# A change to a kernel

A Trainium2 kernel in raw Bass for eight cores. Each change is traced through the code before it is run; then its result is given, and at the end why.

## The inputs

From the reference program:

~~~python
D_MODEL = 1024
BATCH = 8
SEQ = 2048
DEPTH = 4
DEC_BATCH = 128
DEC_SEQ = 8
PAST_LEN = 16384
PAGE_SIZE = 128
E_MIX = 2 * D_MODEL
HEAD_DIM = 128
W_A = 6 * HEAD_DIM
W_B = 4 * HEAD_DIM
W_C = E_MIX - W_A - W_B
N_HEADS_A = W_A // HEAD_DIM
CHUNK = 128
POOL_WINDOWS = (2, 4, 8, 16)
N_POOL_GROUPS = len(POOL_WINDOWS)
POOL_GW = W_B // N_POOL_GROUPS
POOL_BUF = max(POOL_WINDOWS) - 1
CONV_W = 3
CONV_BUF = CONV_W - 1
EPS = 1e-6
IN_WIDTHS = (W_A, W_A, W_A, W_B, W_B, W_C, W_C, W_C, W_C)
IN_TOTAL = sum(IN_WIDTHS)
IN_SPLITS = tuple(int(s) for s in np.cumsum(IN_WIDTHS)[:-1])
kernel_name = "hymba_style_gmlp_pool_shortconv_decode_step"
def setup_inputs(seed: int = 0) -> dict:
    key = jax.random.key(seed)
    ks = jax.random.split(key, 16)
    f = jnp.float32
    nrm = lambda k, s: jax.random.normal(k, s, dtype=f)
    return {
        "x_prompt": nrm(ks[0], (BATCH, SEQ, D_MODEL)),
        "x_sample": nrm(ks[1], (DEC_BATCH, DEC_SEQ, D_MODEL)),
        "state_pool": nrm(ks[2], (DEPTH, DEC_BATCH, POOL_BUF, W_B)),
        "state_conv": nrm(ks[3], (DEPTH, DEC_BATCH, CONV_BUF, W_C)) * 0.5,
        "pre_norm_g": 1.0 + 0.05 * nrm(ks[4], (DEPTH, D_MODEL)),
        "w_in": nrm(ks[5], (DEPTH, D_MODEL, IN_TOTAL)) * D_MODEL ** -0.5,
        "v_norm_g": 1.0 + 0.05 * nrm(ks[6], (DEPTH, W_A)),
        "w_spatial": nrm(ks[7], (DEPTH, N_HEADS_A, CHUNK, CHUNK)) * CHUNK ** -0.5,
        "b_spatial": 1.0 + 0.1 * nrm(ks[8], (DEPTH, N_HEADS_A, CHUNK)),
        "w_pool_group": nrm(ks[9], (DEPTH, N_POOL_GROUPS, POOL_GW, POOL_GW)) * POOL_GW ** -0.5,
        "pool_scale": 1.0 + 0.1 * nrm(ks[10], (DEPTH, W_B)),
        "conv_w": nrm(ks[11], (DEPTH, CONV_W, W_C)) * CONV_W ** -0.5,
        "w_out": nrm(ks[12], (DEPTH, E_MIX, D_MODEL)) * E_MIX ** -0.5,
        "post_norm_g": 1.0 + 0.05 * nrm(ks[13], (DEPTH, D_MODEL)),
    }
~~~

## The kernel

This version passes the check below. Parts that the changes do not touch are left out, as marked.

~~~python
import numpy as np
from contextlib import ExitStack
import concourse.bass as bass
import concourse.mybir as mybir
from concourse.bass_utils import run_bass_kernel_spmd
F32 = mybir.dt.float32
BF16 = mybir.dt.bfloat16
AF = mybir.ActivationFunctionType
ALU = mybir.AluOpType
DEPTH = 4
D = 1024
SEQ = 2048
# ... lines 13 to 15 left out
WA, WB, WC = 768, 512, 768
# ... lines 17 to 21 left out
NT = 17
NTOK = NT * 128
CHUNKS = [(0, 512), (512, 512), (1024, 512), (1536, 512), (2048, 128)]
# ... lines 25 to 27 left out
NAR = 12
NHB = 3
NSTAT = 16
PW = 16 + 512
CW = 2 + 1024
def tile_columns():
    cols = []
    for h in range(6):
        cols += [("za", h, OFF_ZA + h * 128), ("u", h, OFF_U + h * 128)]
    for c in range(6):
        cols += [("cg", c, OFF_CG + c * 128), ("xc", c, OFF_XC + c * 128),
                 ("zc", c, OFF_ZC + c * 128), ("bg", c, OFF_BG + c * 128)]
    for gi in GI_ORDER:
        cols += [("p", gi, OFF_P + gi * 128), ("zb", gi, OFF_ZB + gi * 128)]
    return cols
# ... lines 43 to 57 left out
def plan_first():
# ... lines 59 to 67 left out
    for j in range(NT):
# ... lines 69 to 84 left out
        if j < KOUT:
# ... lines 86 to 88 left out
            last = ("mk", j, 7)
        else:
            pre = ("mk", KOUT - 1, 7) if j == KOUT else ("mm", j - 1)
            step(("mm", j), {"PE": 2.6}, [ready] + old + [(pre, 0.0)], j + 1.0, land_w[7])
            last = ("mm", j)
        step(("vs", j), {"ACT": 1.0}, [(last, 0.1)], j + 1.2)
        step(("vr", j), {"POOL": 1.1}, [(("vs", j), 0.0)], j + 1.2)
        step(("vn", j), {"DVE": 1.02}, [(("vr", j), 0.1)], j + 1.3)
    while steps:
        best = None
        for name, (engs, deps, lead, t0) in steps.items():
            if any(d in steps for d, _ in deps):
                continue
            if name[0] == "sq" and name[1] and ("sq", name[1] - 1) in steps:
                continue
# ... lines 104 to 139 left out
def emit(q, fn, reads=(), writes=(), dsem=None, extra=()):
    deps = {}
    def add(tok):
# ... lines 143 to 150 left out
    for r in reads:
        add(r.w)
    for w in writes:
        add(w.w)
        for tok in w.r.values():
            add(tok)
    for tok in extra:
        add(tok)
    for k, (s, v) in deps.items():
        if q.is_pe and s is q.sem:
            continue
        if q.waited.get(k, 0) >= v:
            continue
# ... lines 164 to 182 left out
def build_nc():
    nc = bass.Bass("TRN2", target_bir_lowering=False, dynamic_dma_scratch_size=8192)
    def din(name, shape):
        return nc.dram_tensor(name, list(shape), F32, kind="ExternalInput").ap()
    def dout(name, shape):
        return nc.dram_tensor(name, list(shape), F32, kind="ExternalOutput").ap()
    x_in = din("x_in", [NT, 128, D])
    sp_in = din("sp_in", [DEPTH, 128, 4 * SB * 23])
    sc_in = din("sc_in", [DEPTH, 128, 6 * SB * 10])
    rows0 = din("rows0", [1, D + WA])
    pre_g = din("pre_g", [DEPTH, 128, D])
    post_g = din("post_g", [DEPTH, 128, D])
# ... lines 195 to 203 left out
    w_out = din("w_out", [DEPTH, 2048, D])
    cstb_d = din("cstb", [128, 256])
    fac_d = din("fac", [128, 64])
    y_o = dout("y_o", [NT, 128, D])
# ... lines 208 to 212 left out
    x_mid = nc.dram_tensor("x_mid", [NT, 128, D], F32, kind="Internal").ap()
    with ExitStack() as es:
        E = es.enter_context
        def sb(name, shape, dt):
            return E(nc.sbuf_tensor("sb_" + name, list(shape), dt))
        PE = Q(nc.tensor, E(nc.semaphore("s_pe")), is_pe=True)
        ACT = Q(nc.scalar, E(nc.semaphore("s_act")))
        DVE = Q(nc.vector, E(nc.semaphore("s_dve")))
# ... lines 221 to 227 left out
        ps = E(nc.psum_tensor("ps", [128, 4096], F32))
        bank_res = [Res() for _ in range(8)]
# ... lines 230 to 234 left out
        stats = sb("stats", [128, NSTAT], F32)
# ... lines 236 to 240 left out
        pre_bc = sb("pre_bc", [128, D], F32)
        post_bc = sb("post_bc", [128, D], F32)
        vb_bc = sb("vb_bc", [128, WA], F32)
        samp_sb = sb("samp", [128, 1536], F32)
        samp = samp_sb[:, 0:4 * SB * 23]
        pcx = sb("pcx", [128, max(2 * PW, CW)], F32)
        hbuf = sb("hbuf", [128, NHB, D], BF16)
        hT = sb("hT", [128, 8, NTOK], BF16)
        mix = sb("mix", [128, 16, NTOK], BF16)
        wout = sb("wout", [128, 16, D], BF16)
        tex = sb("tex", [128, 8, 512], BF16)
        ring = sb("ring", [128, NSLOT * 1024], BF16)
        ar = sb("ar", [128, NAR, 512], F32)
# ... lines 254 to 258 left out
        R = {n: Res() for n in (
            "cstb", "fac", "neghalf", "pscale", "convw", "wmt", "bdt", "wpg", "pre", "post", "vb",
# ... lines 261 to 263 left out
        R_hT = [Res() for _ in range(NT)]
        R_mix = [[Res() for _ in range(NCH)] for _ in range(16)]
        R_vn = [Res() for _ in range(NT)]
        R_ar = [Res() for _ in range(NAR)]
        R_stat = [Res() for _ in range(NSTAT)]
        R_xd = [Res() for _ in range(NT)]
# ... lines 270 to 274 left out
        d_c = {n: mk_dsem("d_" + n) for n in (
            "cstb", "fac", "pscale", "convw", "wmt", "bdt", "wpg", "pre", "post", "vb", "samp")}
# ... lines 277 to 280 left out
        d_hT = [mk_dsem(f"d_hT{j}") for j in range(NT)]
        d_xst = [mk_dsem(f"d_x{j}") for j in range(NT)]
        d_out = mk_dsem("d_out", True)
        st = {"bank": 0, "ar": 0, "stat": 0, "lo": 0, "lay": 0}
        def alloc_banks(n=1):
            p = st["bank"]
# ... lines 287 to 290 left out
            st["bank"] = p + n
            return p
        def alloc_ar(n=1):
            p = st["ar"]
            if p + n > NAR or p < st["lo"]:
                p = st["lo"]
            st["ar"] = p + n
# ... lines 298 to 302 left out
        def bank(b, n=512):
            return ps[:, 512 * b:512 * b + n]
# ... lines 305 to 357 left out
        def act(out, in_, func, reads, writes, scale=1.0, accum=None, extra=()):
            kw = {}
            if accum is not None:
                kw["accum_out"] = accum
            return emit(ACT, lambda a: a.activation(out=out, in_=in_, func=func, scale=scale, **kw),
                        reads=reads, writes=writes, extra=extra)
        def tt(out, in0, in1, op, reads, writes):
            return emit(DVE, lambda v: v.tensor_tensor(out=out, in0=in0, in1=in1, op=op),
                        reads=reads, writes=writes)
        def stt(out, in0, scalar, in1, op0, op1, reads, writes):
            return emit(DVE, lambda v: v.scalar_tensor_tensor(out=out, in0=in0, scalar=scalar, in1=in1,
                                                              op0=op0, op1=op1),
                        reads=reads, writes=writes)
        def sp_dma(out, in_, reads, writes, dsem):
            return emit(SP, lambda s_: s_.dma_start(out=out, in_=in_), reads=reads, writes=writes, dsem=dsem)
        def pool_dma(out, in_, writes, dsem):
            return emit(POOL, lambda g: g.dma_start(out=out, in_=in_), writes=writes, dsem=dsem)
        def rstd(si):
            col = stats[:, si:si + 1]
            emit(POOL, lambda g: g.tensor_scalar(out=col, in0=col, scalar1=EPS, scalar2=None, op0=ALU.add),
                 reads=[R_stat[si]], writes=[R_stat[si]])
            emit(POOL, lambda g: g.tensor_tensor(out=col, in0=col, in1=neghalf[:], op=ALU.pow),
                 reads=[R_stat[si], R["neghalf"]], writes=[R_stat[si]])
            return col
        def mm8(b, wa, c0, n):
            def f(pe):
                for k in range(8):
                    ins = pe.matmul(bank(b, n), lhsT=wa.ap[:, k, :], rhs=hT[:, k, c0:c0 + n],
                                    start=(k == 0), stop=(k == 7))
                return ins
            emit(PE, f, reads=[R_hT[c0 // 128 + i] for i in range(n // 128)] + wa.res, writes=[bank_res[b]])
# ... lines 389 to 391 left out
        def seq(j):
            return (j + 1) % NT
        def load_x(l, j):
            p = (seq(j) % 4) * 2
            src = x_in[j] if l == 0 else x_mid[j]
            ap = ar[:, p:p + 2, :].rearrange("p a b -> p (a b)")
            xbufs[j] = (ap, [R_ar[p], R_ar[p + 1]])
            sp_dma(ap, src, [R_xd[j]], [R_ar[p], R_ar[p + 1]], d_ar[p])
        def load_x0(j, after=()):
            s = j % XSLOTS
            if s < 4:
                ap, rr, ds = ar[:, 2 * s:2 * s + 2, :].rearrange("p a b -> p (a b)"), [R_ar[2 * s], R_ar[2 * s + 1]], d_ar[2 * s]
            else:
                k = s - 4
                ap, rr, ds = wout_f[:, k * D:(k + 1) * D], [R_wout[2 * k], R_wout[2 * k + 1]], d_x0[k]
# ... lines 407 to 410 left out
        def norm_sq(j, junk, rj):
            x, rx = xap(j)
            si = alloc_stat()
            act(junk, x, AF.Square, reads=rx, writes=[rj, R_stat[si]],
                scale=float(D) ** -0.5, accum=stats[:, si:si + 1])
            return si
        def norm_h(j, si, hb):
            x, rx = xap(j)
            stt(hbuf[:, hb, :], x, stats[:, si:si + 1], pre_bc[:], ALU.mult, ALU.mult,
                reads=rx + [R_stat[si], R["pre"]], writes=[R_hb[hb]])
        def pe_transpose(j, b):
            hb = j % NHB
            pt = ps[:, 512 * b:512 * b + 512].bitcast(BF16)
# ... lines 424 to 428 left out
        def evac_transpose(j, b, q):
            src = ps[:, 512 * b:512 * b + 512].bitcast(BF16).rearrange("p (k t) -> p k t", k=8)
            dst = hT[:, :, j * 128:(j + 1) * 128]
            if q is ACT:
                act(dst, src, AF.Copy, reads=[bank_res[b]], writes=[R_hT[j]])
# ... lines 434 to 438 left out
        def v_mm(l, j, b, ks=None):
            wv = W[l]["v"]
            br = [bank_res[b], bank_res[b + 1]]
            def vmm(pe, ks=range(8)):
                for k in ks:
                    for (c0, n, bo) in ((0, 512, 0), (512, 256, 1)):
                        ins = pe.matmul(ps[:, 512 * (b + bo):512 * (b + bo) + n],
                                        lhsT=hT[:, k, j * 128:(j + 1) * 128], rhs=wv.ap[:, k, c0:c0 + n],
                                        start=(k == 0), stop=(k == 7))
                return ins
            if j == 0 or ks:
                for k in ks or range(8):
                    emit(PE, lambda pe: vmm(pe, (k,)), reads=[R_hT[j], wv.kres[k]], writes=br)
            else:
                emit(PE, lambda pe: vmm(pe, range(8)), reads=[R_hT[j]] + wv.kres, writes=br)
        def v_sq(j, b, junk=None):
            si = alloc_stat()
            ju = 8 + j % 2
            ja, rj = junk or (ar[:, ju, :].bitcast(BF16)[:, 0:WA], R_ar[ju])
            act(ja, ps[:, 512 * b:512 * b + WA], AF.Square,
                reads=[bank_res[b], bank_res[b + 1]], writes=[rj, R_stat[si]],
                scale=float(WA) ** -0.5, accum=stats[:, si:si + 1])
            return si
        def v_ev(l, j, b, si):
            br = [bank_res[b], bank_res[b + 1]]
            vps = ps[:, 512 * b:512 * b + WA]
            rs = stats[:, si:si + 1]
            ex = toks_of(mixc_res) if j == 0 else []
            if j == NT - 1:
                sv = 10
                sap = ar[:, sv:sv + 2, :].rearrange("p a b -> p (a b)")[:, 0:WA]
                stt(sap, vps, rs, vb_bc[:], ALU.mult, ALU.mult,
                    reads=br + [R_stat[si], R["vb"]], writes=[R_ar[sv], R_ar[sv + 1]])
                sp_dma(vs_o[l], sap, [R_ar[sv], R_ar[sv + 1]], [], d_out)
                emit(DVE, lambda v: v.tensor_copy(vn[:, j, :], sap), reads=[R_ar[sv], R_ar[sv + 1]],
                     writes=[R_vn[j]])
            else:
                emit(DVE, lambda v: v.scalar_tensor_tensor(out=vn[:, j, :], in0=vps, scalar=rs, in1=vb_bc[:],
                                                           op0=ALU.mult, op1=ALU.mult),
                     reads=br + [R_stat[si], R["vb"]], writes=[R_vn[j]], extra=ex)
        def v_job(l, j):
            b = alloc_banks(2)
            v_mm(l, j, b)
            si = v_sq(j, b)
            rstd(si)
            v_ev(l, j, b, si)
# ... lines 485 to 489 left out
        def load_vb(src):
            sp_dma(vb_bc[:], src, [], [R["vb"]], d_c["vb"])
# ... lines 492 to 496 left out
        def mask_small():
            m = cstb[:, 1, :].unsqueeze(1).to_broadcast([128, 6, 128])
            tt(wmt[:], wmt[:], m, ALU.mult, [R["wmt"], R["cstb"]], [R["wmt"]])
            tt(bdt[:], bdt[:], m, ALU.mult, [R["bdt"], R["cstb"]], [R["bdt"]])
# ... lines 501 to 506 left out
        SETS = ((0, 1, 2), (5, 3, 4))
# ... lines 508 to 511 left out
        def t_in(q, i):
            (B11, r11), (B12, r12) = hblk(0, 2 * q), hblk(0, 2 * q + 1)
            (B21, r21), (B22, r22) = hblk(1, 2 * q), hblk(1, 2 * q + 1)
            T3, T2, T1, T4 = Tin[4 - 4 * q:8 - 4 * q]
            out, a, b_, op = ((T3, (B22, r22), (B12, r12), ALU.subtract), (T2, T3, (B11, r11), ALU.add),
                              (T1, (B22, r22), T2, ALU.subtract), (T4, (B21, r21), T2, ALU.subtract))[i]
            tt(out[0], a[0], b_[0], op, a[1] + b_[1], out[1])
        class Pair:
            def __init__(self, w1, w2):
# ... lines 521 to 525 left out
                self.S = []
                for _ in range(3):
# ... lines 528 to 535 left out
                    self.S.append((ap, [R_S[k]], ex))
                (s1, r1, e1), (s2, r2, e2), (s4, r4, e4) = self.S
# ... lines 538 to 540 left out
                t(s1, A21[0], A22[0], ALU.add, w2.res, r1, e1)
                t(s2, s1, A11[0], ALU.subtract, r1 + w1.res, r2, e2)
                t(s4, A12[0], s2, ALU.subtract, r2 + w1.res, r4, e4)
# ... lines 544 to 547 left out
        def prod4(lhs, lres, rhs, b, first):
            def f(pe):
                for k in range(4):
                    ins = pe.matmul(bank(b), lhsT=lhs[:, k, :], rhs=rhs[0][:, k, :], start=(first and k == 0),
# ... lines 552 to 558 left out
        def wino_flush():
            for name in ("a", "p4", "b", "u", "m", "c", "z"):
# ... lines 561 to 565 left out
        def unit(p, q, c11, c12, nxt, ex):
            X, Z, Y = SETS[un["set"]]
            un["set"] ^= 1
            T3, T2, T1, T4 = Tin[4 - 4 * q:8 - 4 * q]
            B11, B21, B22 = hblk(0, 2 * q), hblk(1, 2 * q), hblk(1, 2 * q + 1)
            (s1, r1, _), (s2, r2, _), (s4, r4, _) = p.S
            at = lambda name: [g() for g in ex.get(name, [])]
            at("0")
            p5, u1, v = alloc_ar(), alloc_ar(), alloc_ar()
            prod4(p.A11[0], p.A11[1], B11, X, True)
            act(bank(Y), bank(X), AF.Copy, reads=[bank_res[X]], writes=[bank_res[Y]])
            prod4(s1, r1, T1, Z, True)
            act(ar[:, p5, :], bank(Z), AF.Copy, reads=[bank_res[Z]], writes=[R_ar[p5]])
            at("1")
            hook("a")
            hook("p4")
            at("2")
            hook("b")
            prod4(s2, r2, T2, Y, False)
            act(ar[:, u1, :], bank(Y), AF.Copy, reads=[bank_res[Y]], writes=[R_ar[u1]])
            hook("u")
            at("3")
            prod4(s4, r4, B22, Z, False)
            tt(ar[:, u1, :], bank(Z), ar[:, u1, :], ALU.add, [bank_res[Z], R_ar[u1]], [R_ar[u1]])
            hook("m")
            at("4")
            prod4(p.A12[0], p.A12[1], B21, X, False)
            c11(bank(X), bank_res[X])
            hook("c")
            at("5")
            prod4(p.A21[0], [p.r3] + p.w2.res, T3, Y, False)
            act(ar[:, v, :], bank(Y), AF.Copy, reads=[bank_res[Y]], writes=[R_ar[v]])
            c12(ar[:, u1, :], R_ar[u1])
# ... lines 599 to 601 left out
            def m22():
                tt(ar[:, v, :], ar[:, v, :], ar[:, p5, :], ALU.add, [R_ar[v], R_ar[p5]], [R_ar[v]])
                return ar[:, v, :], R_ar[v]
            d = nxt(m22, (bank(Y), bank_res[Y]))
            d["p4"] = [lambda: prod4(p.A22[0], p.A22[1], T4, Y, False)]
            pend.append(d)
        def sx(i):
            return samp_sb[:, 960 + 128 * i:1088 + 128 * i]
        def copy_to_ar(ap, r, func):
            k = alloc_ar()
            act(ar[:, k, :], ap, func, reads=[r], writes=[R_ar[k]])
            return ar[:, k, :], R_ar[k]
# ... lines 614 to 616 left out
        def a_unit(l, h, q, p, prep, work=()):
            bb = post_bc[:, h * 128:(h + 1) * 128]
            so, ga = {}, {}
            def spatial(ci):
                c0, n = CHUNKS[ci]
                nj, j0 = n // 128, c0 // 128
                wsrc = wmt if ci < 4 else bdt
                b = spare()
                def f(pe):
                    for jj in range(nj):
                        ins = pe.matmul(ps[:, 512 * b + jj * 128:512 * b + (jj + 1) * 128],
# ... lines 628 to 632 left out
            def bias(ci, b):
                c0, n = CHUNKS[ci]
                nj = n // 128
                if ci < 4:
                    k = alloc_ar()
                    o, ro = ar[:, k, 0:n], R_ar[k]
                    bia = bb.unsqueeze(1).to_broadcast([128, nj, 128])
                    tt(o.rearrange("p (n t) -> p n t", t=128), bank(b, n).rearrange("p (n t) -> p n t", t=128),
                       bia, ALU.add, [bank_res[b], R["post"]], [ro])
                else:
                    o, ro = sx(2), R_sx[2]
                    bia = bb[:, 0:ST].unsqueeze(1).to_broadcast([128, SB, ST])
                    tt(s16(o), s16(bank(b, n)), bia, ALU.add, [bank_res[b], R["post"]], [ro])
                so[ci] = (o, ro)
            def s_za():
                b = spare()
                mm8(b, p.w1, *n4)
                act(sx(0), bank(b, 128), AF.Silu, reads=[bank_res[b]], writes=[R_sx[0]])
            def s_u():
# ... lines 652 to 654 left out
                tt(sx(1), bank(b, 128), sx(0), ALU.mult, [bank_res[b], R_sx[0]], [R_sx[1]])
            def s_fin():
                bias(4, spatial(4))
                tt(mix[:, h, 2048:2176], so[4][0], sx(1), ALU.mult, [so[4][1], R_sx[1]], [R_mix[h][4]])
# ... lines 659 to 663 left out
            def gate(i, ap, r):
                g, rg = ga[i]
                tt(g, ap, g, ALU.mult, [r, rg], [rg])
            def final(i):
                ci = 2 * q + i
                c0, n = CHUNKS[ci]
                tt(mix[:, h, c0:c0 + n], so[ci][0], ga[i][0], ALU.mult, [so[ci][1], ga[i][1]], [R_mix[h][ci]])
# ... lines 671 to 689 left out
        def a_stage(l, p, work=()):
            got = {0: p}
            st["ar"] = 0
# ... lines 693 to 706 left out
        def c_pairs(l, c, q, pa, pb, prep_a, prep_b, vn_t):
            lc = l * 6 + c
            cw = convw[:, lc * 3:lc * 3 + 3]
            X = csmp[:, c]
            rs = [R["samp"]]
            cg, xs, ys, gs = {}, {}, {}, {}
            def tap0(taps, yv, rd, ry):
                emit(ACT, lambda a_: a_.activation(out=yv, in_=taps[0], func=AF.Copy, scale=cw[:, 0:1]),
                     reads=list(rd) + [R["convw"]], writes=[ry])
            def tap(t_, taps, yv, rd, ry):
                stt(yv, taps[t_], cw[:, t_:t_ + 1], yv, ALU.mult, ALU.add, list(rd) + [R["convw"], ry], [ry])
            def staps():
                return [X[:, :, i:i + 8] for i in range(3)], s16(sx(1)), rs, R_sx[1]
            def s_cg():
                b = spare()
                mm8(b, pa.w1, *n4)
                act(sx(0), bank(b, 128), AF.Copy, reads=[bank_res[b]], writes=[R_sx[0]])
            def s_xc():
# ... lines 725 to 727 left out
                tt(X[:, :, 2:10], s16(bank(b, 128)), s16(sx(0)), ALU.mult, [bank_res[b], R_sx[0]], rs)
            def s_zc():
                b = spare()
                mm8(b, pb.w1, *n4)
                act(sx(2), bank(b, 128), AF.Silu, reads=[bank_res[b]], writes=[R_sx[2]])
            def s_bg():
# ... lines 734 to 736 left out
                tt(sx(2), bank(b, 128), sx(2), ALU.mult, [bank_res[b], R_sx[2]], [R_sx[2]])
                emit(DVE, lambda v: v.tensor_tensor(out=mix[:, 10 + c, 2048:2176], in0=sx(1), in1=sx(2), op=ALU.mult),
                     reads=[R_sx[1], R_sx[2]], writes=[R_mix[10 + c][4]], extra=vn_t)
            def cg1(ap, r):
                cg[0] = copy_to_ar(ap, r, AF.Copy)
            def cg2(ap, r):
                cg[1] = (ap, r)
            def cx1(m22):
# ... lines 745 to 750 left out
                tt(cxb[:, 514:1026], ap, cg[1][0], ALU.mult, [r, cg[1][1]], [R_pc[1]])
            def cx0(ap, r):
                tt(cxb[:, 2:514], ap, cg[0][0], ALU.mult, [r, cg[0][1]], [R_pc[0]])
            def ptaps(i):
                if i not in ys:
                    ys[i] = alloc_ar()
                return [cxb[:, i * 512 + t_:i * 512 + t_ + 512] for t_ in range(3)], ar[:, ys[i], :], \
                    (R_pc if i else R_pc[0:1]), R_ar[ys[i]]
# ... lines 759 to 765 left out
            def gate(i, ap, r):
                g, rg = gs[i]
                tt(g, ap, g, ALU.mult, [r, rg], [rg])
            def final(i):
                ci = 2 * q + i
                c0, n = CHUNKS[ci]
                g, rg = gs[i]
                y, ry = ar[:, ys[i], :], R_ar[ys[i]]
                emit(DVE, lambda v: v.tensor_tensor(out=mix[:, 10 + c, c0:c0 + n], in0=y, in1=g, op=ALU.mult),
# ... lines 775 to 795 left out
        def c_stage(l, pr):
            vn_t = toks_of(R_vn)
            for c in range(6):
# ... lines 799 to 806 left out
                if c == 5:
                    sp_dma(nsc_s[l], samp[:, 0:6 * SB * 10], [R["samp"]], [], d_out)
                    sp_dma(samp, sp_in[l], [], [R["samp"]] + R_sx, d_c["samp"])
                c_pairs(l, c, 1, pa, pb, [lambda: prep(1)], [], vn_t)
                pr = got
        def b_stage(l):
# ... lines 813 to 818 left out
            st["ar"] = 0
            st["bank"] = 7
            job = None
            for gi in GI_ORDER:
                order = (0, 1, 2, 3, 4) if gi else (4, 0, 1, 2, 3)
                if gi == 0:
                    st["lo"] = 4
                    load_x(l, NT - 1)
# ... lines 827 to 829 left out
                for ci in order:
                    c0, n = CHUNKS[ci]
                    b = alloc_banks()
                    mm8(b, wp, c0, n)
# ... lines 834 to 837 left out
                    dd = mix[:, 6 + gi, c0:c0 + n]
                    if ci < 4:
                        cur = pbuf[ci % 2]
                        rc = [R_pc[ci % 2]]
                        if ci == 0:
                            emit(DVE, lambda v: v.memset(cur[:, 0:16], 0.0), writes=rc)
                        else:
                            prv = pbuf[(ci - 1) % 2]
                            act(cur[:, 0:16], prv[:, 512:528], AF.Copy, reads=[R_pc[(ci - 1) % 2]], writes=rc)
                        act(cur[:, 16:528], bank(b), AF.Copy, reads=[bank_res[b]], writes=rc)
                        if gi == 0:
                            if ci == 0:
                                act(cur[:, 15:16], cur[:, 16:17], AF.Copy, reads=rc, writes=rc)
                            tt(dd, cur[:, 15:527], cur[:, 16:528], ALU.subtract, rc, [R_mix[6 + gi][ci]])
                        else:
                            s = alloc_ar()
                            S = ar[:, s, :]
                            ini = 0.0 if ci == 0 else ar[:, prevS[0], 511:512]
                            rds = rc + ([] if ci == 0 else [R_ar[prevS[0]]])
                            emit(DVE, lambda v: v.tensor_tensor_scan(
                                out=S, data0=cur[:, 16:528], data1=cur[:, 16 - w:528 - w], initial=ini,
                                op0=ALU.add, op1=ALU.subtract), reads=rds, writes=[R_ar[s]])
                            if ci == 0:
                                tt(S[:, 0:16], S[:, 0:16], fac[:, gi, :], ALU.mult, [R_ar[s], R["fac"]], [R_ar[s]])
                            stt(dd, cur[:, 16:528], float(-w), S, ALU.mult, ALU.add, rc + [R_ar[s]],
                                [R_mix[6 + gi][ci]])
                            prevS[0] = s
                        if ci == 3:
                            act(stp[:, gi, :], cur[:, 528 - HB:528], AF.Copy, reads=rc, writes=[R["stp"]])
                    else:
                        P = psmp[:, gi]
                        rs = [R["samp"]]
                        act(P[:, :, HB:23], s16(bank(b, n)), AF.Copy, reads=[bank_res[b]], writes=rs)
                        d3 = s16(dd)
                        if gi == 0:
                            tt(d3, P[:, :, HB - 1:22], P[:, :, HB:23], ALU.subtract, rs, [R_mix[6 + gi][ci]])
                        else:
                            src, rsrc, lead, step = P, rs, HB, 1
                            while step < w:
# ... lines 877 to 879 left out
                                o = ar[:, q, 0:SB * ln].rearrange("p (s k) -> p s k", k=ln)
                                tot = ln + step
                                base = src.shape[2] - tot
                                tt(o, src[:, :, base + step:base + tot], src[:, :, base:base + ln], ALU.add,
                                   rsrc, [R_ar[q]])
                                src, rsrc, step = o, [R_ar[q]], step * 2
                            stt(d3, P[:, :, HB:23], float(-w), src, ALU.mult, ALU.add, rs + rsrc,
# ... lines 887 to 889 left out
                for ci in order:
                    c0, n = CHUNKS[ci]
                    b = alloc_banks()
                    mm8(b, wz, c0, n)
                    gz = alloc_ar()
                    act(ar[:, gz, 0:n], bank(b, n), AF.Silu, reads=[bank_res[b]], writes=[R_ar[gz]])
                    flush()
                    def group(gi=gi, ci=ci, c0=c0, n=n, gz=gz):
                        b = alloc_banks()
                        dd = mix[:, 6 + gi, c0:c0 + n]
                        rm = R_mix[6 + gi][ci]
                        emit(PE, lambda pe: pe.matmul(bank(b, n), lhsT=wpg[:, gi, :], rhs=dd, start=True, stop=True),
                             reads=[rm, R["wpg"]], writes=[bank_res[b]])
                        stt(dd, bank(b, n), pscale[:, l * 4 + gi:l * 4 + gi + 1], ar[:, gz, 0:n], ALU.mult, ALU.mult,
                            reads=[bank_res[b], R_ar[gz], R["pscale"]], writes=[rm])
                    late[0] = group
                    if gi == 0 and ci == 1:
                        job.s_job(0)
                if gi == 3:
                    slots_a = wp.slots + wz.slots
                    for k in range(8):
                        wout_piece(l, k)
                elif gi == 2:
                    slots_a += wp.slots + wz.slots
                    for k in range(8, 16):
                        wout_piece(l, k)
                elif gi == 1:
                    slots_b = wp.slots + wz.slots
                    slots_b += need(W[l][("p", 0)]).slots + need(W[l][("zb", 0)]).slots
                    job = Out(l, slots_a, slots_b)
                    job.t3()
                release(wp)
                release(wz)
            flush()
            st["lo"] = 0
            job.t1()
            sp_dma(nsp_p[l], stp[:].rearrange("p a b -> p (a b)"), [R["stp"]], [], d_out)
            sp_dma(nsp_s[l], samp, [R["samp"]], [], d_out)
            return job
        class Out:
            def __init__(self, l, slots_a, slots_b):
                self.l = l
                self.last = l == DEPTH - 1
                four = lambda sl: ring[:, sl[0] * 1024:(sl[0] + 4) * 1024].rearrange("p (k e) -> p k e", k=8)
                assert slots_a == list(range(slots_a[0], slots_a[0] + 4))
                assert slots_b == list(range(slots_b[0], slots_b[0] + 4))
                self.B11, self.B12 = wout[:, 0:8, 0:512], wout[:, 0:8, 512:1024]
                self.B21, self.B22 = wout[:, 8:16, 0:512], wout[:, 8:16, 512:1024]
                self.T3, self.T1, self.T2 = four(slots_a), four(slots_b), tex[:]
                self.rT3 = [slot_res[i] for i in slots_a]
                self.rT1 = [slot_res[i] for i in slots_b]
                self.rT2, self.rT4 = [R_tex], [Res()]
                self.rlo, self.rhi = R_wout[0:8], R_wout[8:16]
                self.Rt = [[Res() for _ in range(NT)] for _ in range(2)]
                self.rp5, self.ru1, self.rjunk = Res(), Res(), Res()
                self.p5, self.u1 = samp_sb[:, 0:512], samp_sb[:, 512:1024]
                self.S = {}
                self.si = {}
                self.nsi = {}
            def dve(self, out, a, b, op, reads, writes, extra=()):
                emit(DVE, lambda v: v.tensor_tensor(out=out, in0=a, in1=b, op=op), reads=reads, writes=writes,
                     extra=extra)
            def t3(self):
                self.dve(self.T3, self.B22, self.B12, ALU.subtract, self.rlo + self.rhi, self.rT3)
            def t2(self):
                self.dve(self.T2, self.T3, self.B11, ALU.add, self.rT3 + self.rlo, self.rT2, toks_of(R_S[0:8]))
            def t1(self):
                self.dve(self.T1, self.B22, self.T2, ALU.subtract, self.rT2 + self.rhi, self.rT1)
            def t4(self):
                self.dve(self.B12, self.B21, self.T2, ALU.subtract, self.rT2 + self.rlo + self.rhi, self.rT4,
                         extra=[self.plain_tok])
            def blk(self, h, t):
                return mix[:, 8 * h:8 * h + 8, t * 128:(t + 1) * 128]
            def mixw(self, h, t):
                ci = min(t // 4, 4)
                return [R_mix[k][ci].w for k in range(8 * h, 8 * h + 8)]
            def s_job(self, p):
                t1, t2 = 2 * p, 2 * p + 1
                Rt = self.Rt
                flat = lambda ap: ap.rearrange("p (k t) -> p k t", k=8)
                if p == 0:
                    s1, s2, s4 = ((flat(hbuf[:, i, :]), R_hb[i]) for i in range(3))
                else:
                    i = p % 2
                    if p <= 2:
                        t = NT - 1 if p == 1 else 0
                        s1, s2 = (self.blk(1, t), Rt[1][t]), (self.blk(0, t), Rt[0][t])
                    else:
                        t = 2 * (p - 3)
                        s1, s2 = (self.blk(1, t), Rt[1][t]), (self.blk(1, t + 1), Rt[1][t + 1])
                    s4 = (flat(pcx[:, i * PW:i * PW + 512].bitcast(BF16)), R_pc[i])
                s3 = (self.blk(0, t2), Rt[0][t2])
                self.S[p] = (s1, s2, s3, s4)
                ex = self.mixw(0, t1) + self.mixw(1, t1) + (toks_of(R_S[8:14]) if p == 0 else [])
                A11, A12, A21, A22 = self.blk(0, t1), self.blk(1, t1), self.blk(0, t2), self.blk(1, t2)
                self.dve(s1[0], A21, A22, ALU.add, [Rt[0][t2], Rt[1][t2]], [s1[1]], ex)
                self.dve(s2[0], s1[0], A11, ALU.subtract, [s1[1], Rt[0][t1]], [s2[1]], ex)
                self.dve(s4[0], A12, s2[0], ALU.subtract, [Rt[1][t1], s2[1]], [s4[1]], ex)
                self.dve(s3[0], A11, A21, ALU.subtract, [Rt[0][t1]], [s3[1]], ex)
            def prod(self, lhs, rhs, rhs_res, b, first, ex=()):
                def f(pe):
                    for k in range(8):
                        ins = pe.matmul(bank(b), lhsT=lhs[0][:, k, :], rhs=rhs[:, k, :], start=(first and k == 0),
                                        stop=(k == 7), skip_group_check=not first)
                    return ins
                emit(PE, f, reads=[lhs[1]] + rhs_res, writes=[bank_res[b]], extra=ex)
            def plain(self):
                t = NT - 1
                b = self.bs = 4
                def f(pe):
                    for k in range(16):
                        for half in range(2):
                            ins = pe.matmul(bank(b + half), lhsT=mix[:, k, t * 128:(t + 1) * 128],
                                            rhs=wout[:, k, half * 512:(half + 1) * 512],
                                            start=(k == 0), stop=(k == 15))
                    return ins
                self.plain_tok = emit(PE, f, reads=[R_mix[k][4] for k in range(16)] + R_wout +
                                      [self.Rt[0][t], self.Rt[1][t]], writes=[bank_res[b], bank_res[b + 1]])
            def banks(self, p):
                b = 4 * (p % 2)
                return b, b + 1, b + 2, b + 3
            def row(self, j):
                if j == NT - 1:
                    return self.bs
                return 4 * ((j // 2) % 2) + 2 * (j % 2)
# ... lines 1015 to 1037 stand in the diff
                if not self.last:
                    si = self.nsi[j] = norm_sq(j, samp_sb[:, 1024:1536].bitcast(BF16), self.rjunk)
                    rstd(si)
            def nh(self, j):
                if self.last:
                    return
                hb = seq(j) % NHB
                norm_h(j, self.nsi[j], hb)
                t_job(j, hb)
                if seq(j) + 4 < NT:
                    load_x(self.l, seq(j) + 3)
            def c22(self, n):
                X, Z, Y, Wb = self.banks(n)
                self.dve(bank(Wb), bank(Y), self.p5, ALU.add, [bank_res[Y], self.rp5], [bank_res[Wb]])
            def p4(self, n):
                t2 = 2 * n + 1
                X, Z, Y, Wb = self.banks(n)
                self.prod((self.blk(1, t2), self.Rt[1][t2]), self.B12, self.rlo + self.rT4, Y, False)
            def run(self):
                l, last = self.l, self.last
                prev2 = lambda n: NT - 1 if n == 0 else 2 * n - 1
                self.plain()
                load_x(l, 1)
# ... lines 1061 to 1070 stand in the diff
                        self.prod(s1, self.T1, self.rT1, Z, True)
                    if n >= 1:
                        self.nsq(prev2(n - 1))
                        self.c22(n - 1)
                    if cur:
                        act(self.p5, bank(Z), AF.Copy, reads=[bank_res[Z]], writes=[self.rp5],
                            extra=toks_of([R["samp"]]))
                    if n >= 1:
                        self.post_g(2 * n - 2)
                        self.post_add(2 * n - 2)
                    if cur:
                        self.prod(A11, self.B11, self.rlo, X, True, self.mixw(0, t1))
                        act(bank(Y), bank(X), AF.Copy, reads=[bank_res[X]], writes=[bank_res[Y]])
                    if n >= 1:
                        self.nsq(2 * n - 2)
                    if n == 0:
                        self.t4()
                    if n + 1 < NP:
                        self.s_job(n + 1)
                    if n >= 1:
                        self.p4(n - 1)
                    self.post_sq(prev2(n))
                    if cur:
                        self.prod(s4, self.B22, self.rhi, Z, False)
                    if n >= 1:
                        self.nh(2 * n - 2)
                        self.nh(prev2(n - 1))
                    if cur:
                        self.prod(s2, self.T2, self.rT2, Y, False)
                    self.post_g(prev2(n))
                    if cur:
                        act(self.u1, bank(Y), AF.Copy, reads=[bank_res[Y]], writes=[self.ru1],
                            extra=toks_of([R["samp"]]))
                        self.dve(bank(Z), bank(Z), self.u1, ALU.add, [bank_res[Z], self.ru1], [bank_res[Z]])
                    self.post_add(prev2(n))
                    if cur:
                        self.prod(A12, self.B21, self.rhi, X, False, self.mixw(1, t1))
                        self.post_sq(t1)
                        self.prod(s3, self.T3, self.rT3, Y, False)
                        if not last and 3 <= n <= 6:
                            ex = toks_of([R_mix[k][ci] for k in range(8) for ci in range(2)] + self.Rt[0][0:6])
# ... lines 1112 to 1117 stand in the diff
                vs = {}
                def vsq(j, b):
                    vs[j] = v_sq(j, b, (tex[:, 0:2, 0:384], R_tex))
                    rstd(vs[j])
                v_mm(l, 0, 0)
                self.nsq(t1 - 1)
                self.c22((NT - 3) // 2)
                self.post_g(t1)
                vsq(0, 0)
                v_mm(l, 1, 2)
                self.p4((NT - 3) // 2)
                self.post_add(t1)
                v_ev(l, 0, 0, vs[0])
                vsq(1, 2)
                v_mm(l, 2, 0)
                self.nh(t1 - 1)
                self.post_sq(t2)
                v_ev(l, 1, 2, vs[1])
                self.nsq(t1)
                v_mm(l, 3, 2)
                self.post_g(t2)
                vsq(2, 0)
                self.nh(t1)
                v_ev(l, 2, 0, vs[2])
                self.post_add(t2)
                v_mm(l, 4, 4)
                vsq(3, 2)
                v_ev(l, 3, 2, vs[3])
                self.nsq(t2)
                v_mm(l, 5, 6)
                vsq(4, 4)
                v_ev(l, 4, 4, vs[4])
                self.nh(t2)
                vsq(5, 6)
                v_ev(l, 5, 6, vs[5])
                st["bank"] = 0
                sp_dma(samp[:, 0:960], sc_in[l], [], [R["samp"], self.rp5, self.ru1, self.rjunk] + R_sx, d_c["samp"])
                sp_dma(post_bc[:, 0:768], b_sp[l], [], [R["post"]], d_c["post"])
                st["lay"] = l
        emit(POOL, lambda g: g.memset(neghalf[:], -0.5), writes=[R["neghalf"]])
        emit(ACT, lambda a_: a_.activation(out=stats[:, 0:1], in_=neghalf[:], func=AF.Square),
             reads=[R["neghalf"]], writes=[R_stat[0]])
        rows = mix[0:1, 8:10, :].rearrange("p k t -> p (k t)").bitcast(F32)
        v_row = rows[:, D:D + WA]
        g_row = rows[:, 0:D]
        one = rows[:, D + WA:D + WA + 128]
# ... lines 1164 to 1166 left out
        emit(SP, lambda s_: s_.dma_start(out=rows[:, 0:D + WA], in_=rows0), writes=[r_row], dsem=d_row)
# ... lines 1168 to 1175 left out
        def spread(row, rr, n, b):
            for h in range(0, n, 512):
                m = min(512, n - h)
                emit(PE, lambda pe: pe.matmul(bank(b + h // 512, m), lhsT=one, rhs=row[:, h:h + m], start=True,
                                              stop=True), reads=[rr, r_one], writes=[bank_res[b + h // 512]])
        def spread_copy(n, dst, rd, b):
            emit(DVE, lambda v: v.tensor_copy(dst, ps[:, 512 * b:512 * b + n]),
                 reads=[bank_res[b], bank_res[b + 1]], writes=[rd])
        spread(g_row, r_row, D, 0)
        spread_copy(D, pre_bc[:], R["pre"], 0)
# ... lines 1186 to 1188 left out
        for (kind, j, *k), eng in plan_first():
            if kind == "sq":
                stat_of[j] = norm_sq(j, samp_sb[:, 1024:1536].bitcast(BF16), r_junk)
            elif kind == "rs":
                rstd(stat_of[j])
            elif kind == "nm":
# ... lines 1195 to 1197 left out
                if j + XSLOTS < NT:
                    load_x0(j + XSLOTS)
                if j == 6:
                    sp_dma(pscale[:], pscale_d, [], [R["pscale"]], d_c["pscale"])
                    sp_dma(fac[:], fac_d.rearrange("p (a b) -> p a b", a=4), [], [R["fac"]], d_c["fac"])
                    sp_dma(convw[:], convw_d, [], [R["convw"]], d_c["convw"])
                    sp_dma(samp[:, 0:960], sc_in[0], [], [R["samp"]], d_c["samp"])
                    sp_dma(post_bc[:, 0:768], b_sp[0], [], [R["post"]], d_c["post"])
# ... lines 1206 to 1231 left out
        for l in range(DEPTH):
            last = l == DEPTH - 1
            if l > 0:
                for j in range(6, NT):
# ... lines 1236 to 1239 left out
                    if j == NT - 2:
# ... lines 1241 to 1243 left out
            if l == 0:
                load_wpg(0)
                psv = pscale[:].rearrange("p (l g) -> p l g", g=4)
                for gi, w in enumerate(POOL_W):
                    emit(DVE, lambda v: v.tensor_scalar(out=psv[:, :, gi], in0=psv[:, :, gi], scalar1=1.0 / w,
                                                        scalar2=None, op0=ALU.mult),
                         reads=[R["pscale"]], writes=[R["pscale"]])
            if not last:
                load_spatial(l + 1)
                load_vb(v_g[l + 1])
                sp_dma(pre_bc[:], pre_g[l + 1], [], [R["pre"]], d_c["pre"])
            sp_dma(post_bc[:], post_g[l], [], [R["post"]], d_c["post"])
            c_stage(l, pr)
            sp_dma(nsc_p[l], stc[:].rearrange("p a b -> p (a b)"), [R["stc"]], [], d_out)
            job = b_stage(l)
            if not last:
                load_wpg(l + 1)
            job.run()
        for dsm in d_xst + [d_out]:
# ... lines 1263 to 1266 left out
def kernel(x_prompt, x_sample, state_pool, state_conv, pre_norm_g, w_in, v_norm_g,
# ... lines 1268 to 1281 left out
    for i, (_, _, c0) in enumerate(TILE_COLS):
        w_t[:, i] = wk[:, :, :, c0:c0 + 128].transpose(0, 2, 1, 3)
# ... lines 1284 to 1289 left out
    shared = {
        "rows0": f(np.concatenate([pre_norm_g[0], v_norm_g[0]])[None, :]), "pre_g": bc(pre_norm_g), "post_g": bc(post_norm_g), "v_g": bc(v_norm_g),
# ... lines 1292 to 1298 left out
    for b in range(NCORE):
# ... lines 1300 to 1304 left out
        in_maps.append({
            "x_in": np.concatenate([x_prompt[b].reshape(16, 128, D), x_sample[ss].reshape(1, 128, D)], axis=0),
# ... lines 1307 to 1310 left out
    y = np.stack([rs[b]["y_o"] for b in range(NCORE)], axis=0)
    y_p = y[:, :16].reshape(NCORE, SEQ, D)
    y_s = y[:, 16].reshape(NCORE * SB, ST, D)
# ... lines 1314 to 1321 left out
    return tuple(np.ascontiguousarray(a.astype(np.float32)) for a in (y_p, y_s, nsp_p, nsc_p, nsp_s, nsc_s, vs))
~~~

## The check

Each version is built for the chip and then run in the instruction-level simulator with its race detector on. The run must end, and the outputs must be finite and agree with the reference within bounds. A version can fail by a data race, a semaphore race, a deadlock, NaN or inf, wrong values, a read of memory that it has not written, or a refusal by the build. The simulator fills memory that was never written with NaN and refuses most reads of bytes that still belong to an earlier tile. The race detector takes semaphore waits and drains, with what follows from them, as order. Queue order serves between TensorE's matmuls and transposes, except in the row-tile case below; on another engine it does not order a compute instruction's write after an earlier compute instruction's read, whatever the distance. It also counts as data races, when nothing orders them, two engines on one PSUM bank and 32-partition quadrant, reads included; two matmuls from different row tiles of one tiling mode into one bank and quadrant; and two Pool instructions in which different Q7 cores both read or both write the same 16 partitions, the cores being counted from each operand's start partition. A wait on an engine's compute instruction covers its earlier compute instructions. Most reads of SBUF or PSUM bytes last written under another tensor's name are refused, padding included.

## Change 1, to the kernel above

~~~diff
--- before.py
+++ after.py
@@ -1015,23 +1015,25 @@
             def post_sq(self, j):
                 b = self.row(j)
                 br = [bank_res[b], bank_res[b + 1]]
-                tm = 8 + (seq(j) % 2) * 2
                 si = self.si[j] = alloc_stat()
-                act(ar[:, tm, :].bitcast(BF16), ps[:, 512 * b:512 * b + D], AF.Square, reads=br,
-                    writes=[R_ar[tm], R_ar[tm + 1], R_stat[si]], scale=float(D) ** -0.5, accum=stats[:, si:si + 1])
+                act(samp_sb[:, 1024:1536].bitcast(BF16), ps[:, 512 * b:512 * b + D], AF.Square, reads=br,
+                    writes=[self.rjunk, R_stat[si]], scale=float(D) ** -0.5, accum=stats[:, si:si + 1])
                 rstd(si)
             def post_g(self, j):
                 b = self.row(j)
-                si = self.si[j]
                 tm = 8 + (seq(j) % 2) * 2
-                stt(ar[:, tm:tm + 2, :].rearrange("p a b -> p (a b)"), ps[:, 512 * b:512 * b + D],
-                    stats[:, si:si + 1], post_bc[:], ALU.mult, ALU.mult,
-                    reads=[bank_res[b], bank_res[b + 1], R_stat[si], R["post"]], writes=[R_ar[tm], R_ar[tm + 1]])
+                tt(ar[:, tm:tm + 2, :].rearrange("p a b -> p (a b)"), ps[:, 512 * b:512 * b + D], post_bc[:], ALU.mult,
+                   [bank_res[b], bank_res[b + 1], R["post"]], [R_ar[tm], R_ar[tm + 1]])
             def post_add(self, j):
                 tm = 8 + (seq(j) % 2) * 2
                 x, rx = xap(j)
-                tt(x, x, ar[:, tm:tm + 2, :].rearrange("p a b -> p (a b)"), ALU.add, rx + [R_ar[tm], R_ar[tm + 1]], rx)
-                sp_dma((y_o if self.last else x_mid)[j], x, rx, [R_xd[j]], d_xst[j])
+                si = self.si[j]
+                cols = ((0, D),) if not self.last or j < NT - 2 else ((0, 512), (512, D))
+                t = ar[:, tm:tm + 2, :].rearrange("p a b -> p (a b)")
+                for c0, c1 in cols:
+                    stt(x[:, c0:c1], t[:, c0:c1], stats[:, si:si + 1], x[:, c0:c1], ALU.mult, ALU.add,
+                        rx + [R_ar[tm], R_ar[tm + 1], R_stat[si]], rx)
+                    sp_dma((y_o if self.last else x_mid)[j][:, c0:c1], x[:, c0:c1], rx, [R_xd[j]], d_xst[j])
                 if self.last and 4 <= seq(j) + 3 < NT:
                     load_x(self.l, seq(j) + 2)
             def nsq(self, j):
@@ -1061,10 +1063,13 @@
                 load_x(l, 2)
                 NP = (NT - 1) // 2
                 vstat = {}
-                for n in range(NP + (1 if last else 0)):
+                for n in range(NP):
                     cur = n < NP
                     t1 = 2 * n
                     X, Z, Y, Wb = self.banks(n)
+                    if cur and last and n == NP - 1:
+                        self.last_pair(n)
+                        continue
                     if cur:
                         s1, s2, s3, s4 = self.S[n]
                         A11, A12 = (self.blk(0, t1), self.Rt[0][t1]), (self.blk(1, t1), self.Rt[1][t1])
@@ -1112,6 +1117,35 @@
                             load_wv(l + 1, range(2 * n - 6, 2 * n - 4), ex)
                 if not last:
                     self.border()
+            def last_pair(self, n):
+                t1 = 2 * n
+                X, Z, Y, Wb = self.banks(n)
+                s1, s2, s3, s4 = self.S[n]
+                self.c22(n - 1)
+                self.prod((self.blk(0, t1), self.Rt[0][t1]), self.B11, self.rlo, X, True, self.mixw(0, t1))
+                act(bank(Y), bank(X), AF.Copy, reads=[bank_res[X]], writes=[bank_res[Y]])
+                self.prod(s1, self.T1, self.rT1, Z, True)
+                act(self.p5, bank(Z), AF.Copy, reads=[bank_res[Z]], writes=[self.rp5])
+                self.post_g(t1 - 2)
+                self.post_add(t1 - 2)
+                self.p4(n - 1)
+                self.post_sq(t1 - 1)
+                self.prod(s2, self.T2, self.rT2, Y, False)
+                act(self.u1, bank(Y), AF.Copy, reads=[bank_res[Y]], writes=[self.ru1])
+                self.post_g(t1 - 1)
+                self.prod(s4, self.B22, self.rhi, Z, False)
+                self.dve(bank(Z), bank(Z), self.u1, ALU.add, [bank_res[Z], self.ru1], [bank_res[Z]])
+                self.post_add(t1 - 1)
+                self.prod(s3, self.T3, self.rT3, Y, False)
+                self.c22(n)
+                self.prod((self.blk(1, t1), self.Rt[1][t1]), self.B21, self.rhi, X, False, self.mixw(1, t1))
+                self.post_sq(t1)
+                self.p4(n)
+                self.post_g(t1)
+                self.post_sq(t1 + 1)
+                self.post_add(t1)
+                self.post_g(t1 + 1)
+                self.post_add(t1 + 1)
             def border(self):
                 l = self.l + 1
                 t1, t2 = NT - 3, NT - 2
~~~

### Trace

1. The diff, hunk by hunk.
- `post_sq`: the junk output moves from `ar[:, tm, :]` to `samp_sb[:, 1024:1536]` as bf16, guarded by `self.rjunk`.
- `post_g`: becomes `tt` of PSUM and `post_bc` into `ar[tm:tm+2]`; the read of `R_stat[si]` goes.
- `post_add`: becomes `stt` with the statistic; in the last layer for j ≥ 15 it splits into two column halves with two stores on `d_xst[j]`.
- `run`: the loop is `range(NP)`, NP = 8; the last layer's n = 7 goes to `last_pair`.
- `last_pair`: new order of products on banks 4 to 7 and of the `post_*` calls for j = 12 to 15.

2. Arithmetic. Before: t = (ps·rstd)·g, then x + t. After: t = ps·g, then `(t * stats) + x` with `ALU.mult, ALU.add`. All is fp32, so only rounding differs. `stt` has two SBUF tensors and a pointer scalar, all from partition 0; `tt` has one PSUM input. The junk slice is 512 fp32 = 1024 bf16 columns, matching D.

3. The removed wait. `post_sq` (ACT) and `post_g` (DVE) both list `bank_res[b], bank_res[b + 1]` only as reads. `emit` adds for a read only `add(r.w)`, so two readers are not ordered by the bank. In the passing code two links ordered them: `post_g` read `R_stat[si]`, last written by Pool's `rstd`, which waited on the Square; and both wrote `R_ar[tm]`. Both links are gone: `post_sq` writes `self.rjunk`, and `post_g` no longer reads the statistic. The Trainium skill, "PSUM — Partial Sum Buffer", states that ScalarE and VectorE on one bank and quadrant collide even when both only read, and the check counts it as a race. Question: does any other DVE wait cover the Square before `post_g`? Call sites in `run` and `last_pair` follow.

4. Layer 0, n = 0, j = `prev2(0)` = 16, banks 4 and 5 from `plain`. Order: `post_sq(16)` on ACT, `prod(s4 … Z)`, `prod(s2 … Y)`, `post_g(16)`.
- `post_g(16)` waits on `bank_res[4].w` = `plain_tok` (PE), on `R["post"]` (a DMA), and on users of `R_ar[8], R_ar[9]` (seq(16) = 0, tm = 8), all from `b_stage`.
- DVE instructions between `post_sq(16)` and `post_g(16)`: none, since the `nh` calls sit under `if n >= 1`.
- Earlier DVE work, `t4` and `s_job(1)`, is emitted before the Square, so its waits cannot name it.
- `prod(s2 … Y)` waits on ACT's copy `act(bank(Y), bank(X) …)`, which precedes the Square on ACT, and `post_g(16)` does not wait on that product either.
- The first DVE wait on a later ACT instruction is `self.dve(bank(Z), bank(Z), self.u1 …)`, after `post_g(16)`.

Nothing printed orders ACT's read of banks 4 and 5 against DVE's read of the same banks over all 128 partitions. This is an unordered pair on one bank and quadrant.

5. Middle trips, odd j. At n = 1, j = 1, `row(1)` = 2, banks 2 and 3 (Y, Wb of pair 0). `p4(0)` writes bank 2, `post_sq(1)` reads, then `nh(0)`, `nh(16)`, `post_g(1)`. `norm_h` waits on `R_stat[nsi]`, from `nsq(0)` and `nsq(16)`, both emitted before `post_sq(1)`. `t_job` lies in lines left out; whether it adds a DVE wait on ACT is not printed. The printed waits leave the pair open again.

6. Middle trips, even j. `post_sq(0)` at the end of n = 0 reads banks 0 and 1. At n = 1 DVE runs `c22(0)`, reading `self.rp5` whose writer is n = 0's p5 copy, earlier than the Square. `post_g(0)` follows, waiting on PE for bank 0 and DVE's own add for bank 1. ACT's `nsq(16)` and new p5 copy come later, but DVE does not wait on them before `post_g(0)`. The same open pair appears on banks 0 and 1.

7. Later writes to those banks. A following PE write adds every token in `w.r`, ACT's and DVE's alike, e.g. `prod(s1 … Z, True)` at n = 1 on bank 5. Overwrites stay ordered.

8. The junk region. `samp` spans columns 0 to 4·SB·23; with 128 sample sequences over 8 cores SB = 16, giving 1472. `b_stage` ends with `sp_dma(nsp_s[l], samp, [R["samp"]] …)`, a read of columns 1024 to 1471. The first junk write is now `post_sq(16)`, with a fresh `rjunk`. It follows on ACT the p5 copy carrying `extra=toks_of([R["samp"]])` in the same trip, so ACT has already waited for those tokens, provided `toks_of` (left out) includes readers. Between `post_sq` and `nsq`, `self.rjunk` is in both write lists. `border` lists `self.rjunk` for its `samp` load. No conflict follows from the printed lines.

9. Statistic lifetime. `NSTAT` = 16 slots. `si` is now read at `post_add`, a few allocations after `post_sq`; each trip allocates four. `reads` includes `R_stat[si]`, so a reuse waits for it.

10. `last_pair(7)`: X, Z, Y, Wb = 4, 5, 6, 7, t1 = 14.
- Coverage: trip 6 leaves `post_sq(12)` done; `last_pair` completes 12, then runs 13, 14, 15 fully. j = 16 was stored at n = 0.
- `c22(6)` reads p5 before the new copy, ordered through `rp5`.
- Accumulation flags: the ACT copy into Y precedes `prod(s2 … Y, False)` as in the loop; X gets `True` then `False`; Z likewise. Y's written bits come from earlier matmuls without a clearing `start` on bank 6 in this loop.
- `c22(7)` reads Y after `s3`, before `p4(7)` writes it; `bank_res[Y]` orders this.
- `post_g(13)` follows `post_sq(13)` and the u1 copy, but waits on neither; `post_g(14)` follows `post_sq(14)` with only `p4(7)` between. Both pairs are open as in step 4.

11. Split store, j = 15 only in this path and j = 16 at n = 0 (`j < NT - 2` false). The second `stt` writes `rx`, so it waits on the first DMA's read; the second DMA writes `R_xd[j]` and waits on the first. `d_xst[j]` reaches two increments of 16 in sequence, with one DMA in flight at a time. Loads: `post_add(12)` has seq 13, 16 < 17, loads tile 15; later calls load nothing, as before.

12. Weighing. The build should accept the operands, and the values would be right under a serial order. The removed `R_stat[si]` and `R_ar[tm]` links leave ScalarE's Square and VectorE's `post_g` reading the same PSUM banks with no wait between them. This holds on every schedule, first in layer 0 at j = 16 on banks 4 and 5, and again at even j and in `last_pair`. The junk write against the `nsp_s` store ranks lower and appears closed by the `extra` wait. The forecast is a data race reported as a PSUM bank conflict.

Verdict before the run: it fails with a data race (chance of passing: 5 in 100).

### Result

The version failed with a data race.

~~~text
PsumBankConflict: PSUM bank conflict (core 0): DVE READ(ps) and the earlier Activation READ(ps) both use PSUM bank 4, partitions 0-31, and nothing orders them: the earlier instruction is Activation instruction #348 and engine DVE is only synchronized with Activation instructions through #345.
Prior Instruction I-5032 : ACT Activation out=[dt.bfloat16@sb_samp_set+2048:[[3072, 128], [1, 1024]], dt.float32@sb_stats_set+2:[[16, 128], [1, 1]]] in=[dt.float32@ps_set+2048:[[4096, 128], [1, 1024]], 0, 0.03125, 0] func=ActivationFunctionType.Square  update:S[s_act]++1
Current Instruction I-5056 : DVE TensorTensor out=[dt.float32@sb_ar_set+4096:[[6144, 128], [1, 1024]]] in=[dt.float32@ps_set+2048:[[4096, 128], [1, 1024]], dt.float32@sb_post_bc_set:[[1024, 128], [1, 1024]]] op=AluOpType.mult  update:S[s_dve]++1
~~~

## Trying a fix

Steps 3 and 4 found this: ACT #348 is the Square of `post_sq(16)` reading bank 4, and the DVE TensorTensor is `post_g(16)`, synchronized only through #345. The repair needs a direct wait on each Square, covering every row while leaving `rstd` outside `post_g`.

~~~diff
--- before.py
+++ after.py
@@ -946,4 +946,5 @@
                 self.S = {}
                 self.si = {}
+                self.sqtok = {}
                 self.nsi = {}
             def dve(self, out, a, b, op, reads, writes, extra=()):
@@ -1017,5 +1018,5 @@
                 br = [bank_res[b], bank_res[b + 1]]
                 si = self.si[j] = alloc_stat()
-                act(samp_sb[:, 1024:1536].bitcast(BF16), ps[:, 512 * b:512 * b + D], AF.Square, reads=br,
+                self.sqtok[j] = act(samp_sb[:, 1024:1536].bitcast(BF16), ps[:, 512 * b:512 * b + D], AF.Square, reads=br,
                     writes=[self.rjunk, R_stat[si]], scale=float(D) ** -0.5, accum=stats[:, si:si + 1])
                 rstd(si)
@@ -1023,6 +1024,6 @@
                 b = self.row(j)
                 tm = 8 + (seq(j) % 2) * 2
-                tt(ar[:, tm:tm + 2, :].rearrange("p a b -> p (a b)"), ps[:, 512 * b:512 * b + D], post_bc[:], ALU.mult,
-                   [bank_res[b], bank_res[b + 1], R["post"]], [R_ar[tm], R_ar[tm + 1]])
+                self.dve(ar[:, tm:tm + 2, :].rearrange("p a b -> p (a b)"), ps[:, 512 * b:512 * b + D], post_bc[:], ALU.mult,
+                         [bank_res[b], bank_res[b + 1], R["post"]], [R_ar[tm], R_ar[tm + 1]], [self.sqtok[j]])
             def post_add(self, j):
                 tm = 8 + (seq(j) % 2) * 2
~~~

Each `post_g(j)` now waits on the ACT token of its own Square, so the two reads of a row's banks are ordered in the loop, `border` and `last_pair`. Every call site emits `post_sq(j)` first, so the key exists and no waiting cycle arises. The remaining risks are the junk region against the `nsp_s` store and the split stores, neither reached by the failing run; both appear ordered by printed waits. Chance of passing: 90 in 100.

The patched version passed the check.

The run confirms that the wait on each Square's token cures the race; the patched version was not run on a chip. It adds no surplus order: the kernel before the change ordered these reads through `rstd`. Only their forbidden overlap goes. The forecast's "neither reached by the failing run" is false for the junk region: the message's earlier instruction is that write. For the junk region the forecast's "ordered by printed waits" also rests on `toks_of`, whose body is left out. The passing run reported no other fault.

## Why change 1 failed

The rule comes from the check: two engines on one bank and quadrant need an order, reads included. Before the change, `post_g` was held behind the Square by its read of `R_stat[si]` and its write of `R_ar[tm]`.

A chip would be harmed when the two reads overlap (not run). The Trainium skill, "PSUM — Partial Sum Buffer", reports a collision error and mostly wrong data for such a pair of readers.

The trace in hindsight. Steps 3 and 4 decided it, and they hold.

Step 9 is false in "each trip allocates four". The trip n = 0 and the last layer's trips up to n = 6 allocate two, since `nsq` is skipped or does nothing there, and `last_pair` allocates three. Fewer allocations only lengthen a slot's life, so the step's conclusion stands.

Step 5 rested on the left-out `t_job`. Step 8 rested on the left-out `toks_of` and on SB = 16. The patched version keeps the junk write in `samp_sb`, the split store and `last_pair`, which settles the doubt of step 8 for the simulator only. Neither run shows what `t_job` waits on, so step 5's doubt stays open. The other open pairs of steps 5, 6 and 10 are closed by the same wait.

To carry over. When an operand or a junk output is moved out of an instruction that reads PSUM, list the waits that came through that operand. Then check that waits, direct or through another engine, still order ScalarE and VectorE readers of the same bank and 32-partition quadrant, since a tracker that orders reads only after writes adds none between two reads.
